# A change to a kernel

A Trainium2 kernel in Tile. Each change is traced through the code before it is run; then its result is given, and at the end why.

## The inputs

From the reference program:

~~~python
D_MODEL = 1024
BATCH = 1
SEQ = 256
DEPTH = 2
GRID_W = 64
CTX_LEN = 256
D_FF = 2816
FFN_RES_WEIGHT = 0.5
N_MOD = 9
EPS = 1e-6
ROPE_THETA = 10000.0
Q_BLOCK = 128
F_FLOOR = 1e-20
A_WIDTH = 256
A_GROUP = 16
A_GROUPS = A_WIDTH // A_GROUP
A_STATE = 64
DT_MIN = 1e-3
DT_MAX = 1e-1
B_HEADS = 4
B_NOPE = 64
B_ROPE = 32
B_V = 64
B_Q_LORA = 192
B_KV_LORA = 128
C_HEADS = 4
C_DK = 64
C_DV = 64
C_CHUNK = 64
D_HEADS = 4
D_KV_HEADS = 2
D_HEAD = 64
N_BRANCH = 4
BRANCH_W = 256
IN_SPLITS = (A_WIDTH,
             B_Q_LORA, B_KV_LORA, B_ROPE,
             C_HEADS * C_DK, C_HEADS * C_DV, C_HEADS * C_DK, C_HEADS * C_DK, C_HEADS * C_DV,
             D_HEADS * D_HEAD, D_KV_HEADS * D_HEAD, D_KV_HEADS * D_HEAD,
             N_BRANCH * D_MODEL)
N_IN = sum(IN_SPLITS)
kernel_name = 'hybrid_s5_mla_hgrn2_gqa_block'
~~~

The reference program's inputs, by name, type and shape:

~~~text
x: float32 [1, 256, 1024]
c: float32 [1, 1024]
ctx: float32 [1, 256, 1024]
c_ctx: float32 [1024]
w_ada: float32 [2, 1024, 9216]
b_ada: float32 [2, 9216]
norm_pre: float32 [2, 3, 1024]
norm_post: float32 [2, 3, 1024]
ffn_w1: float32 [2, 2, 1024, 2816]
ffn_w3: float32 [2, 2, 1024, 2816]
ffn_w2: float32 [2, 2, 2816, 1024]
w_in: float32 [2, 1024, 6496]
s5_lambda_re: float32 [2, 2, 16, 64]
s5_lambda_im: float32 [2, 2, 16, 64]
s5_log_dt: float32 [2, 2, 16]
s5_b_re: float32 [2, 2, 16, 64, 16]
s5_b_im: float32 [2, 2, 16, 64, 16]
s5_c_re: float32 [2, 2, 16, 16, 64]
s5_c_im: float32 [2, 2, 16, 16, 64]
s5_d: float32 [2, 256]
s5_w_glu: float32 [2, 256, 256]
mla_q_norm: float32 [2, 192]
mla_w_uq: float32 [2, 192, 384]
mla_kv_norm: float32 [2, 128]
mla_w_ukv: float32 [2, 128, 512]
hgrn_lb_raw: float32 [2, 2, 256]
hgrn_o_norm: float32 [2, 64]
gqa_q_norm: float32 [2, 64]
gqa_k_norm: float32 [2, 64]
w_branch: float32 [2, 4, 256, 1024]
w_out: float32 [2, 1024, 1024]
~~~

## The kernel

This version passes the check below. Parts that the changes do not touch are left out, as marked.

~~~python
from contextlib import ExitStack
import numpy as np
import concourse.bass as bass
from concourse import mybir
F32 = mybir.dt.float32
F32R = mybir.dt.float32r
I32 = mybir.dt.int32
AF = mybir.ActivationFunctionType
ALU = mybir.AluOpType
AX = mybir.AxisListType
PSUM = bass.MemoryType.PSUM
P = 128
D = 1024
KB = D // P
NTOK = 512
NCTX = 256
DFF = 2816
FB = DFF // P
EPS = 1e-6
DEPTH = 2
CTX_T = (0, NCTX)
LAT_T = (NCTX, NTOK)
ALL_T = (0, NTOK)
O_U, O_CQ, O_CKV, O_KR = 0, 256, 448, 576
O_QC, O_VC, O_FF, O_FB, O_GC = 608, 864, 1120, 1376, 1632
O_QD, O_KD, O_VD, O_GATE = 1888, 2144, 2272, 2400
P_QD, P_VD, P_CQ, P_CKV, P_QC, P_FF, P_FB, P_GC, P_VC, P_U, P_GATE = 0, 3, 4, 6, 7, 9, 11, 13, 15, 17, 19
FIRST = (P_FF, P_FB, P_QC, P_GC)
HEADS_D = (0, 2, 1, 3)
def w2_block_order():
    two = [(kb, m0 + m) for m0 in range(0, KB - 4, 2) for kb in range(FB) for m in range(2)]
    return two + [(kb, m) for m in range(KB - 4, KB) for kb in range(FB)]
def blocks_of(w):
    r, c = w.shape
    return np.asarray(w).reshape(r // P, P, c // P, P).transpose(0, 2, 1, 3)
def pieces_of(blocks):
    b = np.asarray(blocks)
    n = b.shape[0]
    return np.ascontiguousarray(b.reshape(n // 8, 8, P, P).transpose(0, 2, 1, 3).reshape(n // 8, P, 8 * P))
def col_piece(w, cols):
    return w[:, cols].reshape(KB, P, P).transpose(1, 0, 2).reshape(P, KB * P)
def rope_const(rot_dim):
    n_rows = NCTX // 64
    rows = np.repeat(np.arange(n_rows, dtype=np.float32), 64)
    cols = np.tile(np.arange(64, dtype=np.float32), n_rows)
    half = rot_dim // 2
    q = rot_dim // 4
    inv = (np.float32(10000.0) ** (-np.arange(0, half, 2, dtype=np.float32) / np.float32(half))).astype(np.float32)
    ang = np.concatenate([rows[:, None] * inv] * 2 + [cols[:, None] * inv] * 2, axis=-1).astype(np.float32)
    sign = np.where(np.arange(rot_dim) // q % 2 == 0, np.float32(-1), np.float32(1))
    return np.cos(ang).T.astype(np.float32), (np.sin(ang) * sign).T.astype(np.float32)
def lay_out(inp):
    inp = {k: np.asarray(v) for k, v in inp.items()}
    A = {}
    xt = np.concatenate([inp["ctx"][0], inp["x"][0]], axis=0)
    A["xT"] = xt.T.reshape(KB, P, NTOK).transpose(1, 0, 2)
    cc = np.stack([inp["c_ctx"], inp["c"][0]], axis=-1)
# ... lines 58 to 96 left out
    rope[:, 0], rope[:, 1] = (np.tile(t, (2, 1)) for t in rope_const(64))
# ... lines 98 to 114 left out
    mv = np.zeros((DEPTH, P, 8), np.float32)
    mv[:, :, 0] = inp["mla_q_norm"][:, :P]
    mv[:, :64, 1] = inp["mla_q_norm"][:, P:]
    mv[:, :, 2] = inp["mla_kv_norm"]
    mv[:, :, 3] = np.tile(inp["gqa_q_norm"], (1, 2))
    mv[:, :, 4] = np.tile(inp["gqa_k_norm"], (1, 2))
    mv[:, :, 5] = np.tile(inp["hgrn_o_norm"], (1, 2))
    A["mvec"] = mv
    cst = np.zeros((P, 2 * P + 4), np.float32)
    cst[:, :P] = np.eye(P)
    cst[:, P : 2 * P] = 1.0
    gs = lambda x: x.reshape(DEPTH, 2, 8, 2, 64).transpose(0, 3, 4, 1, 2).reshape(DEPTH, P, 16)
    ldt = np.repeat(inp["s5_log_dt"][..., None], 64, axis=-1)
    A["s5p"] = np.stack([gs(inp["s5_lambda_re"]), gs(inp["s5_lambda_im"]), gs(ldt)], axis=2)
    gb = lambda x: x.reshape(DEPTH, 2, 8, 2, 64, 16).transpose(0, 3, 4, 1, 2, 5).reshape(DEPTH, P, 16, 16)
    A["s5b"] = np.stack([gb(inp["s5_b_re"]), gb(inp["s5_b_im"])], axis=2)
    ct = lambda x: gb(x.transpose(0, 1, 2, 4, 3))
    A["s5c"] = np.stack([ct(inp["s5_c_re"]), ct(inp["s5_c_im"])], axis=2)
    dd = np.zeros((DEPTH, 16, 16, 16), np.float32)
    for m in range(16):
        dd[:, m, :, m] = inp["s5_d"].reshape(DEPTH, 16, 16)[:, :, m]
    A["s5d"] = dd.reshape(DEPTH, 16, 2, 4, 2, 16).transpose(0, 3, 4, 1, 2, 5).reshape(DEPTH, P, 32)
    perm = np.arange(256).reshape(8, 2, 16).transpose(1, 0, 2).reshape(256)
    A["w_glu"] = inp["s5_w_glu"][:, perm][:, :, perm].reshape(DEPTH, 2, P, 256).transpose(0, 2, 1, 3).reshape(DEPTH, P, 512)
    A["lbr"] = inp["hgrn_lb_raw"].reshape(2, DEPTH, 2, P).transpose(3, 0, 1, 2)
    i32 = np.arange(32)
    si, ti = i32[:, None], i32[None, :]
    hm = np.zeros((2, 4, 32, 32), np.float32)
    for n, b in enumerate((16, 8, 4)):
        hm[0, n] = (si // (2 * b) == ti // (2 * b)) & (si % (2 * b) < b) & (ti % (2 * b) >= b)
    hm[0, 3] = (si // 4 == ti // 4) & (si <= ti)
    hm[1] = hm[0].transpose(0, 2, 1)
    A["hmask"] = np.tile(hm.transpose(2, 0, 1, 3), (4, 1, 1, 1))
    cst[:64, 2 * P] = 1.0
    cst[64:, 2 * P + 1] = 1.0
    for q in range(4):
        cst[32 * q, 2 * P + 2] = 1.0
        cst[32 * q + 1, 2 * P + 3] = 1.0
    A["cst"] = cst
    return {k: np.ascontiguousarray(v, dtype=np.float32) for k, v in A.items()}
class Kern:
    def __init__(self, ctx, tc, A, out, dbg=None, upto=None):
        self.ctx, self.tc, self.nc, self.A, self.out = ctx, tc, tc.nc, A, out
        self.dbg = dbg or (lambda name, ap: None)
        self.upto = upto
        self.n = 0
        pool = lambda name, bufs, **k: ctx.enter_context(tc.tile_pool(name=name, bufs=bufs, **k))
        self.cpool = pool("cpool", 1)
        self.small = pool("small", 2)
        self.slots = {t: pool("slot" + t, n) for t, n in (("u", 33), ("f", 22), ("h", 16), ("x", 8))}
        self.wraw = pool("wraw", 3)
        self.wsp = pool("wsp", 4)
        self.banks = {t: pool("bank" + t, n, space=PSUM) for t, n in (("a", 4), ("h", 1), ("f", 3))}
        self.drp = pool("drp", 1, space=bass.MemoryType.DRAM)
        sh = {"G": (2, 2, 2, P, 512), "V": (2, 2, 2, P, 512), "K": (16, 8, 480), "W": (8, 16, 16, P), "R": (2, 2, P, 512), "Z": (2, P, 512)}
        self.s5_dram = [{k: self.drp.tile(list(v), F32, name=f"s5{k}{l}") for k, v in sh.items()} for l in range(DEPTH)]
        self.fillers = []
        self.sx = {}
        self.ahead = []
        self.owed = 0.0
        self.soon, self.extra, self.share, self.kept = [], 0.0, 0.0, 0
        self.beside = []
        self.slow = iter(())
        self.skew, self.early, self.start = 5, 8, 4
        self.later = 200
    def nm(self, s):
        self.n += 1
        return f"{s}{self.n}"
    def u(self, name, dt=F32, tag="u"):
        return self.slots[tag].tile([P, 512], dt, tag=tag, name=self.nm(name))
    def ps(self, name, tag="a"):
        return self.banks[tag].tile([P, 512], F32, tag=tag, name=self.nm(name))
    def fill(self, n):
        self.owed += n
        while self.owed >= 1:
            self.owed -= 1
            if self.step(self.soon):
                self.extra += self.share
                while self.extra >= 1:
                    self.extra -= 1
                    self.step(self.fillers)
            elif not self.step(self.fillers):
                self.owed = 0
    def step(self, lst):
        i = 0
        while i < len(lst):
            try:
                if not next(lst[i]):
                    return True
                i += 1
            except StopIteration:
                lst.pop(i)
        return False
    def pace(self):
        for st in self.beside:
            st[2] += st[1]
            while st[2] >= 1:
                st[2] -= 1
                next(st[0], None)
    def finish(self):
        for st in self.beside:
            for _ in st[0]:
                pass
        self.beside = []
    def behind(self, gen):
        tc = self.tc
        done, mark = False, 0
        while not done:
            now = tc.cur_priority
            tc.cur_priority = max(mark, now + self.later)
            try:
                next(gen)
            except StopIteration:
                done = True
            mark, tc.cur_priority = tc.cur_priority, now
            yield
    def drain(self, gen=None):
        while gen in self.soon if gen else self.soon or self.fillers:
            self.fill(1)
    def rsqrt(self, v, shape, tag):
        nc = self.nc
        s = self.small.tile(shape, I32, tag=tag + "s", name=self.nm("rs"))
        y = self.small.tile(shape, F32, tag=tag + "y", name=self.nm("ry"))
        t = self.small.tile(shape, F32, tag=tag + "t", name=self.nm("rt"))
        nc.vector.tensor_scalar(s, v.bitcast(I32), 1, None, op0=ALU.logical_shift_right)
        nc.vector.tensor_scalar(y.bitcast(I32), s, -1, 0x5F3759DF, op0=ALU.mult, op1=ALU.add)
        for _ in range(3):
            nc.vector.tensor_tensor(t, y, y, op=ALU.mult)
            nc.vector.scalar_tensor_tensor(t, t, -0.5, v, op0=ALU.mult, op1=ALU.mult)
            nc.vector.scalar_tensor_tensor(y, t, 1.5, y, op0=ALU.add, op1=ALU.mult)
        return y
    def stat(self, ps, o, acc, toks):
        a, b = toks
        for j in range((b - a) // P):
            self.nc.tensor.matmul(ps[:, o + j : o + j + 1], acc[:, a + j * P : a + (j + 1) * P], self.ones[:, :1],
                                  start=True, stop=True, skip_group_check=True)
    def cast(self, r, n, rs, o):
        rb = self.ps("rb", "h")
        for j in range(n):
            self.nc.tensor.matmul(rb[:, j * P : (j + 1) * P], r[:, j : j + 1].to_broadcast([P, P]), self.ident,
                                  start=True, stop=True, skip_group_check=True)
        self.nc.scalar.copy(rs[:, o : o + n * P], rb[:, : n * P])
    def split(self, hi, lo, src, scale=1.0):
        if scale == 1.0:
            self.nc.scalar.copy(hi, src)
            self.nc.vector.tensor_tensor(lo, src, hi.bitcast(F32), op=ALU.subtract)
        else:
            self.nc.scalar.activation(hi, src, AF.Copy, scale=scale)
            self.nc.vector.scalar_tensor_tensor(lo, src, scale, hi.bitcast(F32), op0=ALU.mult, op1=ALU.subtract)
    def piece(self, dram, apart=False):
        raw = self.wraw.tile([P, 1024], F32, tag="raw", name=self.nm("raw"))
        self.nc.sync.dma_start(raw, dram)
        if apart:
            hi, lo = (tuple(self.u(n, F32R) for _ in range(2)) for n in ("whi", "wlo"))
            for i in range(2):
                self.split(hi[i], lo[i], raw[:, 512 * i : 512 * i + 512])
            return hi, lo
        hi = self.wsp.tile([P, 1024], F32R, tag="whi", name=self.nm("whi"))
        lo = self.wsp.tile([P, 1024], F32R, tag="wlo", name=self.nm("wlo"))
        self.split(hi, lo, raw)
        return hi, lo
    def cols(self, w, a, b):
        return [t[a // 512][:, a % 512 : a % 512 + b - a] if isinstance(t, tuple) else t[:, a:b] for t in w]
    def mm3(self, ps, w, x, start, stop):
        (wh, wl), (xh, xl) = w, x
        mm = self.nc.tensor.matmul
        mm(ps, wh, xh, start=start, stop=False, skip_group_check=True)
        mm(ps, wh, xl, start=False, stop=False, skip_group_check=True)
        mm(ps, wl, xh, start=False, stop=stop, skip_group_check=True)
    def setup(self):
        nc, A = self.nc, self.A
        const = lambda name, shape: self.cpool.tile(shape, F32, name=name)
        cT = const("cT", [P, KB, 2])
        nc.sync.dma_start(cT, A["cT"])
        self.cS = const("cS", [P, KB, 32])
        nc.vector.memset(self.cS, 0.0)
        nc.scalar.activation(self.cS[:, :, :2], cT, AF.Silu)
        self.x = [self.u("x", tag="x") for _ in range(KB)]
        for kb in range(KB):
            (nc.scalar if kb % 2 else nc.sync).dma_start(self.x[kb], A["xT"][:, kb])
        cst = const("cst", [P, 2 * P + 4])
        nc.sync.dma_start(cst, A["cst"])
        self.ident, self.ones = cst[:, :P], cst[:, P : 2 * P]
        self.hsel, self.qsel = cst[:, 2 * P : 2 * P + 2], cst[:, 2 * P + 2 :]
        self.mod = [[None] * 9 for _ in range(DEPTH)]
        self.gpre = self.vectors("norm_pre", 24, [0])
    def vectors(self, name, w, layers):
        res = []
        for l in layers:
            t = self.cpool.tile([P, w], F32, name=f"{name}{l}")
            self.nc.sync.dma_start(t, self.A[name][l])
            res.append(t)
        return res
    def lower_bounds(self):
        nc = self.nc
        t = self.cpool.tile([P, 2, DEPTH, 2], F32, name="lbr")
        nc.sync.dma_start(t, self.A["lbr"])
        m = self.cpool.tile([P, 2, 2], F32, name="lbm")
        z = self.cpool.tile([P, 2, 2], F32, name="lbz")
        nc.vector.tensor_tensor(m, t[:, :, 0], t[:, :, 1], op=ALU.max)
        for l in range(DEPTH):
            nc.vector.tensor_tensor(t[:, :, l], t[:, :, l], m, op=ALU.subtract)
        nc.scalar.activation(t, t, AF.Exp)
        nc.vector.tensor_tensor(z, t[:, :, 0], t[:, :, 1], op=ALU.add)
        nc.vector.reciprocal(z, z)
        for l in range(DEPTH):
            nc.vector.tensor_tensor(t[:, :, l], t[:, :, l], z, op=ALU.mult)
        self.lb = self.cpool.tile([P, 2, DEPTH, 2], F32, name="lb")
        self.om = self.cpool.tile([P, 2, DEPTH, 2], F32, name="om")
        nc.vector.tensor_copy(m, t[:, :, 0])
        for l in range(DEPTH):
            if l:
                nc.vector.tensor_tensor(m, m, t[:, :, l], op=ALU.add)
            nc.vector.tensor_tensor(self.lb[:, :, l], m, t[:, :, 0], op=ALU.subtract)
        nc.vector.tensor_scalar(self.lb, self.lb, 0.0, 1.0, op0=ALU.max, op1=ALU.min)
        nc.vector.tensor_scalar(self.om, self.lb, -1.0, 1.0, op0=ALU.mult, op1=ALU.add)
    def ada(self, l, js, banks=True):
        nc = self.nc
        new = {j: self.cpool.tile([P, KB, 2], F32, name=f"mod{l}_{j}") for j in js}
        for kh in range(2):
            S = []
            for v in range(2):
                r = self.u("cr")
                p = self.ps("cs", "f") if banks else r
                nc.sync.dma_start(r, self.A["cR"][v, kh])
                nc.scalar.activation(p, r, AF.Silu)
                S.append(p)
            junk = self.u("aj")
            second = self.u("at") if kh else None
            for n, j in enumerate(js):
                t = second[:, 16 * n : 16 * n + 16].rearrange("p (m v) -> p m v", v=2) if kh else new[j]
                for op in range(4):
                    raw = self.wraw.tile([P, 1024], F32, tag="raw", name=self.nm("araw"))
                    nc.sync.dma_start(raw, self.A["w_adaT"][l, kh, j, op])
                    for i in range(2):
                        w = raw[:, 512 * i : 512 * i + 512]
                        for v in range(2):
                            nc.vector.scalar_tensor_tensor(
                                w if v else junk, w, 1.0, S[v], op0=ALU.mult, op1=ALU.mult,
                                accum_out=t[:, 2 * op + i, v : v + 1])
                    if op < 3:
                        yield
                if kh:
                    nc.vector.tensor_tensor(new[j], new[j], t, op=ALU.add)
                    self.modulation(l, j, new[j], new[j])
                yield
    def ada_pe(self, l, j):
        nc = self.nc
        ps = self.ps("adaps", "f")
        for kb in range(KB):
            raw = self.wraw.tile([P, 1024], F32, tag="raw", name=self.nm("araw"))
            nc.sync.dma_start(raw, self.A["w_ada"][l, j, kb])
            for q in range(4):
                nc.tensor.matmul(
                    ps[32 * q : 32 * q + 32, :256], self.cS[:, kb], raw[:, 256 * q : 256 * q + 256],
                    start=kb == 0, stop=kb == KB - 1, tile_position=(0, 32 * q), skip_group_check=True)
            if kb < KB - 1:
                yield
        ev = self.u("adaev")
        nc.vector.tensor_copy(ev[:, :256], ps[:, :256])
        pt = self.ps("adat", "f")
        for h in range(2):
            nc.tensor.transpose(pt[:, h * P : (h + 1) * P], ev[:, h * P : (h + 1) * P], self.ident)
        src = pt[:, :256].rearrange("p (h q v) -> p q h v", h=2, q=4)
        self.modulation(l, j, self.cpool.tile([P, KB, 2], F32, name=f"mod{l}_{j}"), src[:, :, :, :2], "p (q h) v -> p q h v")
        yield
    def modulation(self, l, j, m, src, view="p (q h) v -> p q h v"):
        nc = self.nc
        b = self.small.tile([P, 8], F32, tag="bada", name=self.nm("bada"))
        nc.sync.dma_start(b, self.A["b_ada"][l, :, 8 * j : 8 * j + 8])
        mv = m.rearrange("p (q h) v -> p q h v", h=2)
        if src is m:
            src = mv
        nc.vector.tensor_tensor(mv, src, b.rearrange("p (q h) -> p q h", h=2).unsqueeze(3).to_broadcast([P, 4, 2, 2]), op=ALU.add)
        s = j // 3
        if j % 3 == 1:
            g = self.gpre[l][:, 8 * s : 8 * s + 8]
            nc.vector.scalar_tensor_tensor(
                m, m, 1.0, g.unsqueeze(2).to_broadcast([P, KB, 2]), op0=ALU.add, op1=ALU.mult)
        if j % 3 == 2:
            g = self.gpost[l][:, 8 * s : 8 * s + 8]
            nc.vector.scalar_tensor_tensor(
                m, m, 1.0 if s == 1 else 0.5, g.unsqueeze(2).to_broadcast([P, KB, 2]), op0=ALU.mult, op1=ALU.mult)
        self.mod[l][j] = m
    def halves(self, toks):
        return [(v, t) for v, t in ((0, CTX_T), (1, LAT_T)) if t[0] >= toks[0] and t[1] <= toks[1]]
    def new_h(self):
        return [(self.u("hh", F32R, "h"), self.u("hl", F32R, "h")) for _ in range(KB)]
    def begin(self, lag=1, first=1, spread=3, early=0):
        nc, tc, mark = self.nc, self.tc, 0
        hv = self.halves(ALL_T)
        m = self.mod[0][:2] = [self.cpool.tile([P, KB, 2], F32, name=f"mod0_{j}") for j in range(2)]
        H, ws, banks = self.new_h(), [], []
        def ada(ob):
            ps = self.ps("adaps", "f")
            raw = [self.u("araw", tag="f") for _ in range(4)]
            for i, t in enumerate(raw):
                (nc.scalar if ob >= spread and i % 2 == 0 else nc.sync).dma_start(t, self.A["w_ada0"][ob, :, 512 * i : 512 * i + 512])
            for kb in range(KB):
                q = kb % 4
                nc.tensor.matmul(
                    ps[32 * q : 32 * q + 32, :256], self.cS[:, kb], raw[kb // 2][:, 256 * (kb % 2) : 256 * (kb % 2) + 256],
                    start=kb < 4, stop=kb >= 4, tile_position=(0, 32 * q), skip_group_check=True)
            ev = self.u("adaev")
            nc.vector.tensor_copy(ev[:, :256], ps[:, :256])
            for j in range(2):
                nc.tensor.matmul(ps[:, 256 + 2 * j : 258 + 2 * j], ev[:, j * P : (j + 1) * P], self.qsel,
                                 start=True, stop=True, skip_group_check=True)
            nc.vector.tensor_scalar(m[0][:, ob], ps[:, 256:258], b[:, ob : ob + 1], None, op0=ALU.add)
            nc.vector.tensor_scalar(m[1][:, ob], ps[:, 258:260], b[:, 8 + ob : 9 + ob], 1.0, op0=ALU.add, op1=ALU.add)
            nc.vector.tensor_scalar(m[1][:, ob], m[1][:, ob], self.gpre[0][:, ob : ob + 1], None, op0=ALU.mult)
        def sums():
            acc = self.u("sqa")
            nc.scalar.activation(acc, self.x[0], AF.Square)
            for kb in range(1, KB):
                sq = self.u("sq")
                nc.scalar.activation(sq, self.x[kb], AF.Square)
                nc.vector.tensor_tensor(acc, acc, sq, op=ALU.add)
            return acc
        def scales(acc):
            st = self.ps("st", "h")
            self.stat(st, 0, acc, ALL_T)
            t = self.small.tile([P, 4], F32, tag="sx", name=self.nm("sx"))
            nc.vector.tensor_scalar(t, st[:, :4], 1.0 / D, EPS, op0=ALU.mult, op1=ALU.add)
            for v, _ in hv:
                self.sx[v] = t[:, 2 * v : 2 * v + 2]
            rs = self.u("rbs")
            self.cast(self.rsqrt(t, [P, 4], "sr4"), 4, rs, 0)
            return rs
        b = self.small.tile([P, 16], F32, tag="bada0", name=self.nm("bada"))
        nc.sync.dma_start(b, self.A["b_ada"][0, :, :16])
        acc = sums()
        for t in range(KB + lag):
            if t < KB:
                ada(t)
            if t == early:
                rs = scales(acc)
            ob = t - lag
            if ob < 0:
                continue
            for half in hv:
                p, q = half[1]
                self.pre_block(0, 0, ob, H, half, rs[:, p:q])
            if first <= ob < first + 4:
                ws.append(self.piece(self.A["ffn"][0, ob - first]))
                banks.append(self.ps("h13"))
            now, tc.cur_priority = tc.cur_priority, max(mark, tc.cur_priority + 300)
            for i, w in enumerate(ws):
                for kb in range(ob + 1) if i == ob - first else (ob,):
                    c = slice(kb * P, kb * P + P)
                    self.mm3(banks[i], (w[0][:, c], w[1][:, c]), H[kb], kb == 0, kb == KB - 1)
            mark, tc.cur_priority = tc.cur_priority, now
        tc.cur_priority = mark
        return H, banks
    def pre_block(self, l, s, kb, H, half, rs):
        nc = self.nc
        v, (a, b) = half
        sh, sc = self.mod[l][3 * s], self.mod[l][3 * s + 1]
        hh, hl = H[kb]
        t = self.u("ht")
        nc.vector.scalar_tensor_tensor(
            t[:, a:b], self.x[kb][:, a:b], sc[:, kb, v : v + 1], rs, op0=ALU.mult, op1=ALU.mult)
        nc.scalar.activation(hh[:, a:b], t[:, a:b], AF.Identity, bias=sh[:, kb, v : v + 1])
        nc.vector.scalar_tensor_tensor(
            hl[:, a:b], t[:, a:b], sh[:, kb, v : v + 1], hh[:, a:b].bitcast(F32), op0=ALU.add, op1=ALU.subtract)
    def post_block(self, l, s, m, ps, toks, nxt, tag="u"):
        nc = self.nc
        a, b = toks
        out = self.post
        gp = self.mod[l][3 * s + 2]
        if m not in out["y"]:
            out["y"][m] = self.u("ay")
        y = out["y"][m]
        def add(k, f):
            new = k not in out
            if new:
                out[k] = self.u("sqa")
            t = out[k] if m == 0 else self.u("sq", tag=tag)
            f(t[:, a:b])
            if m:
                nc.vector.tensor_tensor(out[k][:, a:b], out[k][:, a:b], t[:, a:b], op=ALU.add)
        add("yy", lambda t: nc.scalar.activation(t, ps[:, a:b], AF.Square))
        for v, (p, q) in self.halves(toks):
            nc.scalar.activation(y[:, p:q], ps[:, p:q], AF.Identity, scale=gp[:, m, v : v + 1])
        if nxt:
            add("xa", lambda t: nc.vector.tensor_tensor(t, self.x[m][:, a:b], y[:, a:b], op=ALU.mult))
            add("aa", lambda t: nc.scalar.activation(t, y[:, a:b], AF.Square))
    def norms(self, post, nxt, half):
        nc = self.nc
        v, (a, b) = half
        n = (b - a) // P
        st = self.ps("st", "h")
        self.stat(st, 0, post["yy"], (a, b))
        if nxt:
            s2 = self.ps("st", "f")
            self.stat(s2, 0, post["aa"], (a, b))
            self.stat(s2, n, post["xa"], (a, b))
        t = self.small.tile([P, n], F32, tag=f"sv{n}", name=self.nm("sv"))
        nc.vector.tensor_scalar(t, st[:, :n], 1.0 / D, EPS, op0=ALU.mult, op1=ALU.add)
        r = self.rsqrt(t, [P, n], f"sr{n}")
        rs = self.u("rbs", tag="f")
        self.cast(r, n, rs, 0)
        if nxt:
            w = self.small.tile([P, n], F32, tag=f"sx{v}", name=self.nm("sx"))
            nc.vector.tensor_tensor(w, s2[:, :n], r, op=ALU.mult)
            nc.vector.scalar_tensor_tensor(w, s2[:, n : 2 * n], 2.0, w, op0=ALU.mult, op1=ALU.add)
            nc.vector.tensor_tensor(w, w, r, op=ALU.mult)
            nc.vector.scalar_tensor_tensor(w, w, 1.0 / D, self.sx[v], op0=ALU.mult, op1=ALU.add)
            self.sx[v] = w
            r2 = self.rsqrt(w, [P, n], f"sr{n}")
            self.cast(r2, n, rs, n * P)
        return rs
    def lead(self, post, nxt, H, half, rs, blocks=range(KB)):
        nc = self.nc
        v, (a, b) = half
        w = b - a
        for m in blocks:
            y, x = post["y"][m][:, a:b], self.x[m][:, a:b]
            nc.vector.tensor_tensor(y, y, rs[:, :w], op=ALU.mult)
            nc.vector.tensor_tensor(x, x, y, op=ALU.add)
            if nxt:
                self.pre_block(nxt[0], nxt[1], m, H, half, rs[:, w : 2 * w])
    def turn(self, toks, nxt, work, last, ahead=()):
        hv = self.halves(toks)
        H = None
        post = self.post
        held = []
        for i, dram in last:
            held.append((i, self.piece(dram)))
            work(*held[-1], hv[0])
        if nxt:
            H = self.new_h()
        rs = self.norms(post, nxt, hv[0])
        for i, w in held[-4:]:
            work(i, w, hv[1])
        for i, dram in last[:-4]:
            work(i, self.piece(dram), hv[1])
        self.lead(post, nxt, H, hv[0], rs, range(self.early))
        rb = [self.norms(post, nxt, half) for half in hv[1:]]
        self.lead(post, nxt, H, hv[0], rs, range(self.early, KB))
        self.ahead = [self.piece(w, n >= 4) for n, w in enumerate(ahead)]
        for half in hv[1:]:
            self.lead(post, nxt, H, half, rb.pop(0))
        return H
    def ffn(self, l, f, toks, H, nxt, ahead=(), begun=()):
        nc = self.nc
        a, b = toks
        s = 2 * f
        W = self.A["ffn"][2 * l + f]
        G, p13 = [], dict(enumerate(begun))
        hv = self.halves(toks)
        def up(i, w, rng):
            p, q = rng
            if i not in p13:
                p13[i] = self.ps("h13", "f" if 4 <= i < len(ws) else "a")
            for kb in range(KB):
                hh, hl = H[kb]
                self.mm3(p13[i][:, p:q], self.cols(w, kb * P, kb * P + P), (hh[:, p:q], hl[:, p:q]), kb == 0, kb == KB - 1)
        def act(m):
            t, gf = self.u("t"), self.u("gf")
            tag = "f" if m < 11 else "u"
            gh, gl = self.u("gh", F32R, tag), self.u("gl", F32R, tag)
            nc.scalar.activation(t[:, a:b], p13[2 * m][:, a:b], AF.Silu)
            nc.vector.tensor_tensor(gf[:, a:b], t[:, a:b], p13[2 * m + 1][:, a:b], op=ALU.mult)
            nc.scalar.copy(gh[:, a:b], gf[:, a:b])
            nc.vector.tensor_tensor(gl[:, a:b], gf[:, a:b], gh[:, a:b].bitcast(F32), op=ALU.subtract)
            G.append((gh, gl))
        ws, self.ahead = self.ahead, []
        for _, rng in hv if ws else ():
            for i, w in enumerate(ws):
                up(i, w, rng)
        for m in range(max(len(ws), len(begun)) // 2):
            act(m)
        for i in range(2 * len(G), 2 * FB):
            w = self.piece(W[i])
            self.pace()
            up(i, w, toks)
            if i % 2:
                act(i // 2)
        order = w2_block_order()
        self.post = {"y": {}}
        NP = len(order) // 8
        NT = NP - (self.skew if len(hv) > 1 else 0)
        ps, done = {}, {}
        def down(i, w, rngs):
            for n, (kb, m) in enumerate(order[8 * i : 8 * i + 8]):
                parts = [t for _, t in hv] if m >= KB - 3 else [toks]
                c = slice(n * P, n * P + P)
                gh, gl = G[kb]
                for p, q in parts:
                    if rngs is not None and (p, q) != rngs:
                        continue
                    k = done.get((m, p), 0)
                    done[m, p] = k + 1
                    if k == 0:
                        ps[m, p] = self.ps("y")
                    self.mm3(ps[m, p][:, p:q], (w[0][:, c], w[1][:, c]), (gh[:, p:q], gl[:, p:q]), k == 0, k == FB - 1)
                    if k == FB - 1:
                        self.post_block(l, s, m, ps[m, p], (p, q), nxt, "f" if rngs == hv[-1][1] else "h")
        for i in range(NT):
            w = self.piece(W[2 * FB + i])
            self.pace()
            down(i, w, None)
        return self.turn(toks, nxt, lambda i, w, half: down(i, w, half[1]), [(i, W[2 * FB + i]) for i in range(NT, NP)], ahead)
    def proj(self, l, idx, H, toks, tag="a", w=None, ps=None, steps=None):
        a, b = toks
        wh, wl = w or self.piece(self.A["win"][l, idx])
        if ps is None:
            ps = self.ps("pj", tag)
        for kb in range(KB):
            c = slice(kb * P, kb * P + P)
            hh, hl = H[kb]
            self.mm3(ps[:, a:b], (wh[:, c], wl[:, c]), (hh[:, a:b], hl[:, a:b]), kb == 0, kb == KB - 1)
            if kb in (2, 5):
                yield
        return ps
    def now(self, gen):
        while True:
            try:
                next(gen)
            except StopIteration as e:
                return e.value
    def proj_tok(self, l, idx, H, pick, tag="a"):
        W = [self.piece(self.A["win"][l, idx + i]) for i in range(2)]
        acc = []
        for b in range(2):
            ps = self.ps("tk", tag)
            for i, (wh, wl) in enumerate(W):
                for j in range(2):
                    o = ps[:, j * 256 : j * 256 + 256]
                    for k in range(4):
                        c = slice(k * 256, k * 256 + 256)
                        hh, hl = H[4 * i + k]
                        x = (pick(hh, 2 * b + j), pick(hl, 2 * b + j))
                        self.mm3(o, x, (wh[:, c], wl[:, c]), i == 0 and k == 0 and j == 0, i == 1 and k == 3)
                yield
            acc.append(ps)
        return acc
    def headstat(self, blocks, sel, n, dim, toks, tag):
        nc = self.nc
# ... lines 655 to 666 left out
        v = self.small.tile([P, w], F32, tag=f"sv{tag}", name=self.nm("hv"))
# ... lines 668 to 687 left out
    def ropef(self, t, cos, sin, mask):
        nc = self.nc
        u = self.u("rp")
        rows = t.shape[0]
        base = 64 if rows == 32 else 0
        u = u[base : base + rows, : t.shape[1]]
        nc.vector.stream_shuffle(u, t, mask)
        nc.vector.tensor_tensor(u, u, sin, op=ALU.mult)
        nc.vector.tensor_tensor(t, t, cos, op=ALU.mult)
        nc.vector.tensor_tensor(t, t, u, op=ALU.add)
    def attend(self, l, jobs, scale, qtoks):
# ... lines 699 to 701 left out
        out, pair, Y = {}, {}, []
        def unit(n, j, hh):
# ... lines 704 to 708 left out
            m = self.small.tile([P, 4], F32, tag="am", bufs=4, name=self.nm("m"))
# ... lines 710 to 780 left out
    def gqa(self, l, qk, V, qtoks):
        val = [lambda kb, h=h: V[:, kb, 64 * h : 64 * h + 64] for h in range(2)]
        jobs = [([qk[i][:64], qk[i][64:]], [qk[2][:64], qk[2][64:]], val) for i in range(2)]
        return self.attend(l, jobs, 64 ** -0.5, qtoks)
    def mla_proj(self, l, H, qtoks, tag):
# ... lines 786 to 788 left out
        def load(dram, rows):
            raw, hi, lo = self.u("mw"), self.u("mwh", F32R), self.u("mwl", F32R)
            n = dram.shape[-1]
            nc.sync.dma_start(raw[:rows, :n], dram)
            self.split(hi[:rows, :n], lo[:rows, :n], raw[:rows, :n])
            return hi, lo
        R = slice(64, 96)
# ... lines 796 to 808 left out
        one = self.ones[:, :1]
        self.ropef(t[1][R, NCTX:], cos, sin, mask)
        nrm = []
        def norm(i, rows, col, r, toks):
            x = t[i]
            c, d = toks
            rb = self.headcast(r, 0, 1, toks)
            nh, nl = self.u("bnh", F32R), self.u("bnl", F32R)
            n = sq[i]
            nc.vector.scalar_tensor_tensor(
                n[:rows, c:d], x[:rows, c:d], mv[:rows, col : col + 1], rb[:rows, c:d], op0=ALU.mult, op1=ALU.mult)
            self.split(nh[:rows, c:d], nl[:rows, c:d], n[:rows, c:d])
            return nh, nl
# ... lines 822 to 825 left out
        Q, K, V = [], [], []
# ... lines 827 to 858 left out
    def mla(self, l, Q, K, V, qtoks):
        val = lambda kb, h: V[kb // 2][:, 256 * (kb % 2) + 64 * h : 256 * (kb % 2) + 64 * h + 64]
        jobs = []
        for hs in ((0, 1), (2, 3)):
            jobs.append(([Q[h] for h in hs], [K[h] for h in hs], [lambda kb, h=h: val(kb, h) for h in hs]))
        return self.attend(l, jobs, 96 ** -0.5, qtoks)
    def hgrn_values(self, l, H, tag):
        acc = yield from self.proj_tok(l, P_VC, H, lambda h, j: h[:, j * P : (j + 1) * P], tag)
        V = []
        for i in range(2):
            v = self.u("vc")
            self.nc.scalar.copy(v, acc[i])
            V.append(v)
        return V
# ... lines 873 to 878 left out
        def bank(idx, toks):
            if banks is not None:
                return next(nxt)
            return (yield from self.proj(l, idx, H, toks, tag))
# ... lines 883 to 898 left out
    def hgrn(self, l, i, q, g, gt, V, qtoks):
# ... lines 900 to 902 left out
        n0 = 4 - c0
        act, vec, pool, mm = nc.scalar, nc.vector, nc.gpsimd, nc.tensor.matmul
        ch = lambda c: slice(c * P, (c + 1) * P)
        rows = lambda hh: slice(64 * hh, 64 * hh + 64)
        val = lambda c, hh: V[c // 2][:, 256 * (c % 2) + 64 * (2 * i + hh) : 256 * (c % 2) + 64 * (2 * i + hh) + 64]
        S = self.u("cst")
# ... lines 909 to 917 left out
        for d in range(2):
            order = ((0, 1, 2, 3), (1, 0, 3, 2))[d]
            f, kk = gt[d]
            W = self.u("cw")
# ... lines 922 to 928 left out
            et, Q, Kd = self.small.tile([P, 4], F32, tag="et", name=self.nm("et")), self.u("cqd"), self.u("ckd")
# ... lines 930 to 954 left out
            ST = []
# ... lines 956 to 976 left out
            for bs in (64, 32):
# ... lines 978 to 981 left out
                for c in range(c0, 4):
                    for so, to in spots:
                        for hh in range(2):
                            R = rows(hh)
# ... lines 986 to 992 left out
            for n, bs in enumerate((16, 8, 4, 0)):
# ... lines 994 to 1008 left out
                for c in range(c0, 4):
                    for j in range(4):
                        for hh in range(2):
                            w = slice(c * P + 32 * j, c * P + 32 * j + 32)
                            mm(ps[hh][32 * j : 32 * j + 32, c * 32 : c * 32 + 32], kx[rows(hh), w], qx[rows(hh), w],
                               start=True, stop=True, tile_position=(64 * hh, 32 * j), skip_group_check=True)
                mask = self.hmask[:, d, n].bitcast(I32).unsqueeze(1).to_broadcast([P, n0, 32])
                v = lambda t, o: t[:, o : o + P].rearrange("p (c w) -> p c w", c=4)[:, c0:]
                for hh in range(2):
                    vec.copy_predicated(v(cmp_, P * hh), mask, v(ps[hh], 0))
                yield
            for hh in range(2):
                for j in range(4):
                    R = slice(32 * j, 32 * j + 32)
# ... lines 1023 to 1032 left out
        for d, c in last:
            s_, q_ = inter[d, c]
            for hh in range(2):
                R = rows(hh)
# ... lines 1037 to 1039 left out
        for hh in range(2):
            R = rows(hh)
# ... lines 1042 to 1049 left out
    def cmul(self, o, x, y, t, eng=None):
        e = eng or self.nc.vector
        e.tensor_tensor(t[0], x[0], y[0], op=ALU.mult)
        e.tensor_tensor(t[1], x[1], y[1], op=ALU.mult)
        e.tensor_tensor(o[0], t[0], t[1], op=ALU.subtract)
        e.tensor_tensor(t[0], x[0], y[1], op=ALU.mult)
        e.tensor_tensor(t[1], x[1], y[0], op=ALU.mult)
        e.tensor_tensor(o[1], t[0], t[1], op=ALU.add)
    def exp_small(self, x, sm):
        vec = self.nc.vector
        w = x.shape[-1]
        k, r, p, h = (sm(n, w) for n in ("ek", "er", "ep", "eh"))
        e = sm("ee", w).bitcast(I32)
        vec.tensor_scalar(x, x, -174.0, 88.0, op0=ALU.max, op1=ALU.min)
        vec.tensor_scalar(k, x, float(1 / np.log(2)), 12582912.0, op0=ALU.mult, op1=ALU.add)
# ... lines 1065 to 1082 left out
    def s5_tables(self, l):
# ... lines 1084 to 1086 left out
        def sm(name, w=16):
            i = 0 if used[0] + w <= 512 else 1
            used[i] += w
            return box[i][:, used[i] - w : used[i]]
# ... lines 1091 to 1154 left out
        D = self.s5_dram[l]
        G, held = {}, []
        def turned(d, hf, v):
            for ri in range(2):
                pt, vt = self.ps("s5vt", "f"), self.u("s5vt")
                for a in range(4):
                    nc.tensor.transpose(pt[:, a * P : (a + 1) * P], v[ri][:, a * P : (a + 1) * P], self.ident)
                act.copy(vt, pt)
                nc.sync.dma_start(D["V"][d, ri, hf], vt)
                yield
        for d in range(2):
            for hf in range(2):
# ... lines 1167 to 1170 left out
                def pwv(rev, lo):
                    w = [p[:, o, lo : lo + 8] for p in pw]
                    return [(x[:, :, ::-1] if rev else x).unsqueeze(3).to_broadcast(shp) for x in w]
                ta, tb = self.u("s5ta"), self.u("s5tb")
                v = [self.u("s5v"), self.u("s5v")]
                self.cmul([v4(x) for x in v], [bcv(x) for x in bb], pwv(d == 0, 0), (v4(ta), v4(tb)), nc.gpsimd)
                yield
                g = [self.u("s5g"), self.u("s5g")]
                self.cmul([v4(x) for x in g], [bcv(x) for x in c3_], pwv(d == 1, 1), (v4(ta), v4(tb)), nc.gpsimd)
                nc.gpsimd.tensor_scalar(g[1], g[1], -1.0, None, op0=ALU.mult)
                for ri in range(2):
                    G[d, ri, hf] = g[ri]
# ... lines 1183 to 1190 left out
        for ri in range(2):
            t = self.u("s5bd")
            nc.gpsimd.memset(t, 0.0)
            t = t.rearrange("p (a m) -> p a m", m=32)
            for par in range(2):
                R = slice(64 * par, 64 * par + 64)
# ... lines 1197 to 1200 left out
        for hf in range(2):
            ps = self.ps("s5k", "f")
            seen = set()
            def mm(o, d, ri, rhs, stop):
                for q in range(4):
                    r = rhs(q)
                    nc.tensor.matmul(ps[32 * q : 32 * q + 32, o : o + r.shape[-1]], bd[ri][:, 8 * d + 4 * hf + q], r,
                                     start=q not in seen, stop=stop, tile_position=(0, 32 * q), skip_group_check=True)
                    seen.add(q)
# ... lines 1210 to 1224 left out
        for s in range(8):
            nc.sync.dma_start(
                D["W"][s], D["K"].rearrange("m a (b j) -> m (a b) j", b=2)[:, :, 16 * (7 - s) : 16 * (7 - s) + 128])
        rt = [sm("r8") for i in range(4)]
        a, b = [cs, sn], rt[:2]
        for i in range(3):
            self.cmul(b, a, a, (t0, t1))
            a, b = b, (rt[2:] if i == 0 else rt[:2])
            if i == 1:
                b = rt[:2]
        m8 = sm("m8")
        tt(m8, mag, mag, ALU.mult)
# ... lines 1237 to 1261 left out
    def s5_in(self, l, H, tag):
# ... lines 1263 to 1270 left out
        U = []
# ... lines 1272 to 1281 left out
    def s5(self, l, U, qtoks):
        nc, vec, act, mm = self.nc, self.nc.vector, self.nc.scalar, self.nc.tensor.matmul
        D = self.s5_dram[l]
        qa, qb = qtoks
        tt = lambda o, p, q, op: vec.tensor_tensor(o, p, q, op=op)
        def load(src):
            t = self.u("s5l")
            nc.sync.dma_start(t, src)
            return t
        gu = lambda g: U[g // 8][:, 64 * (g % 8) : 64 * (g % 8) + 64]
        XP = {}
        seg = lambda t: t.rearrange("p (a s c) -> p a s c", a=8, s=2)
        for d in range(2):
            E = []
# ... lines 1296 to 1306 left out
            z = load(D["Z"][d])
            rc, rs = seg(rot[0]), seg(rot[1])
            x = [self.u("s5x"), self.u("s5x")]
            t = [self.u("s5t"), self.u("s5t")]
            yield
            tt(seg(x[0]), E[0], rc, ALU.mult)
            tt(seg(t[0]), E[1], rs, ALU.mult)
            tt(x[0], x[0], t[0], ALU.add)
            tt(seg(x[1]), E[1], rc, ALU.mult)
            tt(seg(t[1]), E[0], rs, ALU.mult)
            tt(x[1], x[1], t[1], ALU.subtract)
            yield
# ... lines 1319 to 1326 left out
            for ri, op in ((0, ALU.subtract), (1, ALU.add)):
                xp = self.u("s5xp")
                o, p, q = k64(xp), k64(t[ri]), k64(w[ri])
                if d == 0:
                    nc.gpsimd.memset(o[:, :, 0:1], 0.0)
                    tt(o[:, :, 1:], p[:, :, :63], q[:, :, :63], op)
                else:
                    nc.gpsimd.memset(o[:, :, 31:32], 0.0)
                    tt(o[:, :, 30::-1], p[:, :, :31], q[:, :, :31], op)
                    tt(o[:, :, 63:31:-1], p[:, :, 31:63], q[:, :, 31:63], op)
# ... lines 1337 to 1339 left out
        for hf in range(2):
            W = [load(D["W"].rearrange("s m g j -> (s m) (g j)")[:, 1024 * hf + 512 * i : 1024 * hf + 512 * i + 512]) for i in range(2)]
            G = {(d, ri): load(D["G"][d, ri, hf]) for d in range(2) for ri in range(2)}
            po = [self.ps("s5o") for _ in range(2)]
            R = [slice(64 * par, 64 * par + 64) for par in range(2)]
# ... lines 1345 to 1382 left out
        X = []
# ... lines 1384 to 1387 left out
        Y = []
# ... lines 1389 to 1413 left out
    def merge(self, l, i, Y, scale, G, M, qtoks):
        nc = self.nc
        a, b = qtoks
        X = []
# ... lines 1418 to 1451 left out
    def mix(self, l, qtoks, H, nxt, more, ahead=()):
# ... lines 1453 to 1456 left out
        def held(name, gen):
            out[name] = yield from gen
        def put(i, y, scale, nm):
            for n, t in enumerate(y):
                self.dbg(f"{nm}{l}_{n}", t[:, a:b])
            ask(i)
            self.fillers.append(self.merge(l, i, y, scale, G, M, qtoks))
        def ask(i):
            if i not in asked:
                asked.append(i)
                self.fillers.append(self.gates(l, i, G, qtoks))
# ... lines 1468 to 1471 left out
        self.ahead = []
        for half in hv:
            for k, w in enumerate(ws):
                if k < 2 or half[1][0] >= a:
                    self.now(self.proj(l, None, H, half[1], w=w, ps=banks[k]))
        hm = self.u("hmask")
        self.nc.sync.dma_start(hm[:, :256], self.A["hmask"].rearrange("p a b c -> p (a b c)"))
        self.hmask = hm[:, :256].rearrange("p (a b c) -> p a b c", a=2, b=4)
        q, g, gt = self.now(self.hgrn_proj(l, H, 0, qtoks, banks))
        V = self.now(self.hgrn_values(l, H, "a"))
# ... lines 1482 to 1490 left out
        def hgrn0():
            yc[0] = yield from self.hgrn(l, 0, q, g, gt, V, qtoks)
        def hgrn1():
            self.drain(p1)
            yc[1] = yield from self.hgrn(l, 1, *out["C1"], V, qtoks)
            put(2, yc, 0.5, "yc")
        def gqa():
            self.drain(pD)
            N.append(pB)
            self.slow = more
            y = yield from self.gqa(l, *out["D"], qtoks)
            put(3, y, 1.0, "yd")
            ask(1)
        def mla():
            self.drain(pB)
            N.append(pU)
            y = yield from self.mla(l, *out["B"], qtoks)
            put(1, y, 1.0, "yb")
            ask(0)
        def s5():
            self.drain(pU)
            y = yield from self.s5(l, out["U"], qtoks)
            put(0, y, 0.25, "ya")
# ... lines 1514 to 1516 left out
        for _ in self.slow:
            pass
        self.drain()
        MS = []
# ... lines 1521 to 1526 left out
        NT = KB - (self.skew if len(hv) > 1 else 0)
        def outp(m, w, toks, ps):
            p, q = toks
            for kb in range(KB):
                c = slice(kb * P, kb * P + P)
                self.mm3(ps[:, p:q], (w[0][:, c], w[1][:, c]), [x[:, p:q] for x in MS[kb]], kb == 0, kb == KB - 1)
            self.post_block(l, 1, m, ps, toks, nxt, "f" if toks == hv[-1][1] else "h")
        for m in range(NT):
            outp(m, self.piece(self.A["wout"][l, m]), qtoks, self.ps("wo"))
        return self.turn(qtoks, nxt, lambda m, w, half: outp(m, w, half[1], self.ps("wo")),
                         [(m, self.A["wout"][l, m]) for m in range(NT, KB)], ahead)
    def run(self):
# ... lines 1539 to 1549 left out
        W = self.A["ffn"]
        head = lambda l: [self.A["win"][l, i] for i in FIRST]
        H = self.ffn(0, 0, ALL_T, H, (0, 1), head(0), banks)
        self.finish()
        self.lower_bounds()
        H = self.mix(0, ALL_T, H, (0, 2), (x for j in range(6, 9) for x in self.ada_pe(0, j)), [W[1, i] for i in range(self.start)])
        self.beside = [[self.behind(self.s5_tables(1)), 0.6, 0], [self.behind(self.ada(1, range(3), False)), 0.6, 0]]
        H = self.ffn(0, 1, ALL_T, H, (1, 0), [W[2, i] for i in range(self.start)])
        self.finish()
        self.beside = [[self.behind(self.ada(1, range(3, 9))), 0.9, 0]]
        H = self.ffn(1, 0, ALL_T, H, (1, 1), head(1))
        self.finish()
        H = self.mix(1, LAT_T, H, (1, 2), iter(()), [W[3, i] for i in range(4)])
# ... lines 1563 to 1565 left out
def build(tc, A, out, dbg=None, upto=None):
    with ExitStack() as ctx:
        Kern(ctx, tc, A, out, dbg, upto).run()
def kernel(**inputs):
# ... lines 1570 to 1574 left out
    for name, a in lay_out(inputs).items():
        arrays[f"in_{name}_dram"] = a
        aps[name] = nc.dram_tensor(f"in_{name}_dram", a.shape, F32, kind="ExternalInput").ap()
    out = nc.dram_tensor("out_0_dram", (D, NTOK - NCTX), F32, kind="ExternalOutput").ap()
# ... lines 1579 to 1584 left out
~~~

## The check

Each version is built for the chip and then run in the instruction-level simulator with its race detector on. The run must end, and the outputs must be finite and agree with the reference within bounds. A version can fail by a data race, a semaphore race, a deadlock, NaN or inf, wrong values, a read of memory that it has not written, or a refusal by the build. The simulator fills memory that was never written with NaN and refuses most reads of bytes that still belong to an earlier tile. Tile gives a tile its slot at its first write; tiles of one tag take their slots in the order in which the code first writes them, while other ready work may be reordered; a deadlock over slots is found when the kernel is built. The race detector takes semaphore waits and drains, with what follows from them, as order. Queue order serves between TensorE's matmuls and transposes, except in the row-tile case below; on another engine it does not order a compute instruction's write after an earlier compute instruction's read, whatever the distance. It also counts as data races, when nothing orders them, two engines on one PSUM bank and 32-partition quadrant, reads included; two matmuls from different row tiles of one tiling mode into one bank and quadrant; and two Pool instructions in which different Q7 cores both read or both write the same 16 partitions, the cores being counted from each operand's start partition. A wait on an engine's compute instruction covers its earlier compute instructions. Most reads of SBUF or PSUM bytes last written under another tensor's name are refused, padding included.

## Change 1, to the kernel above

~~~diff
--- before.py
+++ after.py
@@ -232,16 +232,8 @@
         while gen in self.soon if gen else self.soon or self.fillers:
             self.fill(1)
     def rsqrt(self, v, shape, tag):
-        nc = self.nc
-        s = self.small.tile(shape, I32, tag=tag + "s", name=self.nm("rs"))
         y = self.small.tile(shape, F32, tag=tag + "y", name=self.nm("ry"))
-        t = self.small.tile(shape, F32, tag=tag + "t", name=self.nm("rt"))
-        nc.vector.tensor_scalar(s, v.bitcast(I32), 1, None, op0=ALU.logical_shift_right)
-        nc.vector.tensor_scalar(y.bitcast(I32), s, -1, 0x5F3759DF, op0=ALU.mult, op1=ALU.add)
-        for _ in range(3):
-            nc.vector.tensor_tensor(t, y, y, op=ALU.mult)
-            nc.vector.scalar_tensor_tensor(t, t, -0.5, v, op0=ALU.mult, op1=ALU.mult)
-            nc.vector.scalar_tensor_tensor(y, t, 1.5, y, op0=ALU.add, op1=ALU.mult)
+        self.nc.gpsimd.tensor_scalar(y, v, -0.5, None, op0=ALU.pow)
         return y
     def stat(self, ps, o, acc, toks):
         a, b = toks
@@ -531,7 +523,7 @@
         for m in blocks:
             y, x = post["y"][m][:, a:b], self.x[m][:, a:b]
             nc.vector.tensor_tensor(y, y, rs[:, :w], op=ALU.mult)
-            nc.vector.tensor_tensor(x, x, y, op=ALU.add)
+            nc.gpsimd.tensor_tensor(x, x, y, op=ALU.add)
             if nxt:
                 self.pre_block(nxt[0], nxt[1], m, H, half, rs[:, w : 2 * w])
     def turn(self, toks, nxt, work, last, ahead=()):
~~~

### Trace

1. The hunks.
 - Hunk 1, `rsqrt`: small-pool tags `tag+"s"` and `tag+"t"` go, `y` (tag `tag+"y"`, shape as passed) stays. Eleven VectorE instructions become one GpSimd `tensor_scalar(y, v, -0.5, None, op0=ALU.pow)`.
 - Hunk 2, `lead`: the residual add into `self.x[m][:, a:b]` moves from VectorE to GpSimd. Operands are `x` (pool slotx) and `y` (tag "u").
 - No PSUM bank, hand-written semaphore or index is altered.

2. Is any operand of the new `pow` outside GpSimd's reach? The Trainium skill's PSUM page says GpSimd cannot touch PSUM.
 - In `scales`, `v` is `t = self.small.tile([P, 4], F32, tag="sx", ...)`. VectorE writes it from `st[:, :4]`, so the PSUM read stays on VectorE.
 - In `norms`, `v` is first `t` (tag `sv{n}`) and then `w` (tag `sx{v}`), both from `small`.
 - In `headstat`, the call itself is left out. The printed candidate is `v = self.small.tile([P, w], F32, tag=f"sv{tag}", ...)`, also SBUF.
 - Shapes agree: [P,4] for `scales`; for `norms`, n = 256/128 = 2, so [P,2]. All start at partition 0, in fp32.

3. Does GpSimd accept `tensor_scalar` with this op? The kernel already issues `nc.gpsimd.tensor_scalar(g[1], g[1], -1.0, None, op0=ALU.mult)`, which settles the instruction form. Whether `pow` is accepted there, the Trainium skill does not say. No printed line contradicts it, so a build refusal remains a residual risk.

4. Can `pow` get a zero or negative base and give inf or NaN?
 - `scales`: `t = st/1024 + 1e-6`, with `st` a sum of squares, so at least 1e-6. The result is at most 1000.
 - `norms`, first call: the same form over `yy`, at least 1e-6.
 - `norms`, second call: w = (aa·r + 2·xa)·r/1024 + old sx. Here y·r is the increment, so w is the mean of (x + y·r)² plus EPS. Rounding would matter only if x + y·r nearly cancelled over all 1024 features, which this residual stream has no reason to do. The old method would also have been wrong on a negative base.
 - The EPS term of `headstat` is in left-out lines.

5. Are the values the same function? The removed lines start from `0x5F3759DF` and take three Newton steps y·(1.5 − 0.5·v·y²), converging to v^(−1/2) near fp32 precision. `pow` with −0.5 is the same function. The difference is on the order of rounding.

6. Who writes `y` before its readers? The one `pow` covers the whole tile. `cast` reads `r[:, j:j+1]` for j = 0..n−1: 0..3 in `scales`, 0..1 in `norms`. VectorE also reads `r` for `w`. Tile tracks these accesses and puts a semaphore wait between GpSimd and each reader, so no unwritten byte or unordered read appears.

7. Could slot order deadlock? Tag `sr2y` has two slots.
 - First half: `r` takes slot 0, `r2` slot 1.
 - Second half: the new `r` needs slot 0. Its last readers are the first `cast` and the two multiplies into `w`, all before `r2` was traced.
 - The new `r2` then needs slot 1, last read by the earlier `cast(r2, ...)`.
 Each release depends only on earlier code. The removed tags merely free space.

8. Is the moved residual add ordered? First trip, m = 0, half CTX: VectorE writes `y[:, 0:256]` by `rs[:, :w]`, GpSimd reads it and rewrites `x[:, 0:256]`, then `pre_block` reads `self.x[kb][:, a:b]` on VectorE. A middle trip, m = 4, has the same chain on another tile. Last trip, m = 7, half LAT, covers 256:512. Earlier readers of `x`, such as the `xa` multiply in `post_block`, are on VectorE. That write-after-read now crosses engines; Tile records the access and waits. With `nxt` None, `pre_block` is skipped. The output path in `run` is left out, but its reads of `x` are tracked alike.

9. Do Pool neighbours collide across Q7 cores? `pow` and the add start at partition 0 on 128 rows, so core k serves 16k..16k+15 in every operand. The neighbouring `cmul` and `memset` operate on tables and `xp`, also from partition 0; reused slots carry tracked release waits. The GPSIMD page's warning about stale reads needs a different core's partitions; here they coincide. The shared VectorE port costs time only.

10. The riskiest access is the GpSimd rewrite of `x`, closed by the tracked dependency to `pre_block`'s read. The remaining doubt is acceptance of `pow` on GpSimd. The forecast is that the version should pass.

Verdict before the run: it passes the check (chance of passing: 85 in 100).

### Result

The version was refused by the build.

~~~text
AssertionError: tensor_scalar on nc.gpsimd: op0=pow and op1=bypass must each be one of bypass, add, subtract, mult, max, min, is_equal, is_gt, is_ge, is_le, is_lt, the Pool engine's TENSOR_SCALAR op set (neuron-cc: NCC_IXCG966 "Instruction engine check failed (Pool)"; a bit-vector op pair is a Vector-engine-only form there, NCC_IBIR766). not_equal and the bit-vector ops run on nc.vector.tensor_scalar; divide, pow, mod and abs_max on neither engine's tensor_scalar
  line 1537, in run: H, banks = self.begin()
  line 443, in begin: rs = scales(acc)
  line 434, in scales: self.cast(self.rsqrt(t, [P, 4], "sr4"), 4, rs, 0)
  line 236, in rsqrt: self.nc.gpsimd.tensor_scalar(y, v, -0.5, None, op0=ALU.pow)
~~~

## Trying a fix

The message refuses `op0=pow` in the `tensor_scalar` on `nc.gpsimd`; op1, not passed, appears as the allowed `bypass`. The path is `run` line 1537, `begin` 443, `scales` 434, `rsqrt` 236: the first call, on the [P, 4] tile tagged `sx`. The line that hunk 1 added sets it off. `pow` is refused on VectorE's `tensor_scalar` too, so changing the engine cannot cure it. A repair can form v^(-1/2) from allowed operations. The shift that seeds it is a bit operation and stays on VectorE with the integer seed. The three Newton steps need only mult and add, so GpSimd can keep them. Mending `rsqrt` serves all callers; the other printed GpSimd `tensor_scalar` uses mult, and `lead` uses a `tensor_tensor` add.

~~~diff
--- before.py
+++ after.py
@@ -233,6 +233,15 @@
             self.fill(1)
     def rsqrt(self, v, shape, tag):
+        nc = self.nc
+        s = self.small.tile(shape, I32, tag=tag + "s", name=self.nm("rs"))
         y = self.small.tile(shape, F32, tag=tag + "y", name=self.nm("ry"))
-        self.nc.gpsimd.tensor_scalar(y, v, -0.5, None, op0=ALU.pow)
+        t = self.small.tile(shape, F32, tag=tag + "t", name=self.nm("rt"))
+        nc.vector.tensor_scalar(s, v.bitcast(I32), 1, None, op0=ALU.logical_shift_right)
+        nc.vector.tensor_scalar(y.bitcast(I32), s, -1, 0x5F3759DF, op0=ALU.mult, op1=ALU.add)
+        for _ in range(3):
+            nc.gpsimd.tensor_tensor(t, y, y, op=ALU.mult)
+            nc.gpsimd.tensor_tensor(t, t, v, op=ALU.mult)
+            nc.gpsimd.tensor_scalar(t, t, -0.5, 1.5, op0=ALU.mult, op1=ALU.add)
+            nc.gpsimd.tensor_tensor(y, y, t, op=ALU.mult)
         return y
     def stat(self, ps, o, acc, toks):
~~~

Every GpSimd operation in `rsqrt` is now mult or add, and the two seed lines are those of the passing kernel. The tags `s` and `t` return at their former sizes, so space is unchanged. Each Newton step differs from the old one only in rounding. The new risk is twelve dependent GpSimd instructions per call beside left-out GpSimd work, possibly with other start partitions, and the moved residual add, which the refusal kept from being tested. Tracked waits should cover both. Chance of passing: 82 in 100.

The patched version passed the check.

The run confirms that `rsqrt` builds with only mult and add on GpSimd and that the kernel's values hold; the patched version was not run on a chip. The patch cures the fault for the check. It gives up the single instruction: each call now has two VectorE and twelve GpSimd instructions, and the tags `tag + "s"` and `tag + "t"` return. The add in `lead` passed with it, not alone.

## Why change 1 failed

The rule comes from the message: GpSimd's `tensor_scalar` takes only bypass, add, subtract, mult, max, min and five comparisons, and neither engine's form takes `pow`. The removed lines of `rsqrt` were protected because they never asked for a power: they used a logical shift, mult and add, all on VectorE. Shapes, memory and values play no part, nor does the add in `lead`.

On a chip. The build refuses this version, so no program exists and nothing reaches a chip.

The trace in hindsight. Step 3 went wrong. It asked whether GpSimd accepts `tensor_scalar` with `pow` and cited `nc.gpsimd.tensor_scalar(g[1], g[1], -1.0, None, op0=ALU.mult)`, which "settles the instruction form". That line shows only that `mult` is accepted; it says nothing of `pow`. The step left the matter as a residual risk, and step 10 named it as the remaining doubt, yet the forecast was a pass at 85.

The printed code gave a warning, not a proof: no printed line before the change uses `ALU.pow`, and the removed `rsqrt` reached the same function through a shift, the constant `0x5F3759DF` and three Newton steps.

Step 8 is imprecise in placing the earlier readers of `x` on VectorE: `sums` in `begin` also reads `self.x[kb]` on ScalarE. Its conclusion, that the waits rest on Tile's tracking, is not harmed, and the patched version, with the same add, passed. Step 9 names only `cmul` and `memset` as Pool neighbours, while `hgrn` also binds `nc.gpsimd` as `pool`, and the lines that use it are left out; its review of the neighbours is therefore incomplete.

To carry over. When a change puts a new ALU op on an engine's `tensor_scalar`, check that op against that engine's op set for that instruction; another op accepted in the same form proves nothing.
